# A change to a kernel

A Trainium2 kernel in raw Bass. Each change is traced through the code before it is run; then its result is given, and at the end why.

## The inputs

From the reference program:

~~~python
D_MODEL = 1024
BATCH = 1
SEQ = 512
DEPTH = 1
GRID_W = 64
CTX_LEN = 256
RET_HEADS = 4
RET_DK = 128
RET_DV = 128
RET_CHUNK = 128
WIN_HEADS = 8
WIN_KV_HEADS = 2
WIN_HEAD_DIM = 64
WINDOW = 128
WIN_BLOCK = 128
NA_HEADS = 8
NA_HEAD_DIM = 64
NA_ROWS_MAX = 8
NA_COLS = 16
N_EXPERTS = 16
EXPERT_HIDDEN = 1024
CAPACITY_FACTOR = 2
N_BRANCHES = 3
N_MOD = 6
ROPE_BASE = 10000.0
EPS = 1e-6
NEG_INF = -1e30
RET_QK = RET_HEADS * RET_DK
RET_V = RET_HEADS * RET_DV
WIN_Q = WIN_HEADS * WIN_HEAD_DIM
WIN_KV = WIN_KV_HEADS * WIN_HEAD_DIM
NA_W = NA_HEADS * NA_HEAD_DIM
IN_SPLITS = (('q_r', RET_QK), ('k_r', RET_QK), ('v_r', RET_V), ('g_r', RET_V),
             ('q_w', WIN_Q), ('k_w', WIN_KV), ('v_w', WIN_KV),
             ('q_n', NA_W), ('k_n', NA_W), ('v_n', NA_W),
             ('gates', N_BRANCHES * D_MODEL))
IN_COLS = 2 * RET_QK + 2 * RET_V + WIN_Q + 2 * WIN_KV + 3 * NA_W + N_BRANCHES * D_MODEL
KV_NAMES = ('k_r', 'v_r', 'k_w', 'v_w', 'k_n', 'v_n')
def setup_inputs(seed=0):
    out = dict(first_inputs(seed))
    for name, value in second_inputs(seed + 1).items():
        if name != "x":
            out[name + "_2"] = value
    return out
def setup_inputs(seed=0):
    import zlib
    import numpy as np
    out = dict(_drawn_inputs(seed))
    spreads = {}
    factors = {'b_mod': 2.985,
     'g_mix': 7.649,
     'g_ffn': 7.759,
     'ret_gn': 8.0,
     'win_sink': 8.0,
     'na_rpb': 8.0,
     'mla_q_norm_2': 8.0,
     'mla_kv_norm_2': 6.026,
     'gla_af_b_2': 5.416,
     'gla_ab_b_2': 5.725,
     'pool_scale_2': 4.481,
     'gla_af_w2_2': 3.973,
     'gla_ab_w2_2': 3.941,
     'gla_norm_2': 4.794}
    for name, (base, spread) in spreads.items():
        noise = np.random.default_rng([zlib.crc32(name.encode()), seed]).standard_normal(out[name].shape)
        drawn = base * np.exp(spread * noise) if base else spread * noise
        out[name] = jnp.asarray(drawn.astype(out[name].dtype))
    for name, factor in factors.items():
        out[name] = (out[name] * factor).astype(out[name].dtype)
    return out
~~~

## The kernel

This version passes the check below. Parts that the changes do not touch are left out, as marked.

~~~python
import concourse.bass as bass
from concourse import mybir
from contextlib import ExitStack
import numpy as np
P = 128
D = 1024
KT = D // P
CTX, SEQ = 256, 512
TOK = CTX + SEQ
TT = TOK // P
EPS = 1e-6
NE, CAP, FF = 16, 64, 1024
# ... lines 13 to 26 left out
LAYERS = (0, 1)
# ... lines 28 to 32 left out
def stream_plan():
    def cols(w, lead, name, c0, n):
        return [((name, t), w, lead, None, np.arange(c0 + t * P, c0 + t * P + P)) for t in range(n)]
# ... lines 36 to 41 left out
    def mod2(l, b):
        return rhs("mod_w_2", (l,), (("mod2", l), b), b * D, D, per=1)
# ... lines 44 to 55 left out
    for f in range(0, KT, 2):
        for b, w, rows in ((0, "w_ret", None), (1, "w_win", win_rows), (2, "w_na", None)):
            for g in (f, f + 1):
                c0 = B1["gates"] + b * D + g * P
# ... lines 60 to 75 stand in the diff
        small[0:16] = B2["af"] + np.arange(16)
        small[32:48] = B2["ab"] + np.arange(16)
        small[64:96] = B2["kr"] + np.arange(32)
        out.append((("small", l), w, (l,), None, small))
# ... lines 80 to 178 left out
        "t_count": np.broadcast_to(inv_count.reshape(1, -1), (P, 4 * TOK)).astype(f),
    }
# ... lines 181 to 186 stand in the diff
CHUNK_DECAYS_AT = (2, 1)
# ... lines 188 to 208 left out
def program(nc, dram, scratch, out):
# ... lines 210 to 227 left out
    with ExitStack() as ctx:
        def sbuf(name, cols):
            return ctx.enter_context(nc.sbuf_tensor(name, [P, cols], f32))
        with nc.sbuf_tensor("residual", [P, KT * TOK], f32) as R, nc.sbuf_tensor("hidden", [P, KT * TOK], f32) as H:
            R3, H3 = (a[:, :].rearrange("p (k t) -> p k t", k=KT) for a in (R, H))
# ... lines 233 to 235 left out
        with nc.sbuf_tensor("late_slots", [P, 4096], f32) as late:
# ... lines 237 to 245 left out
        with nc.sbuf_tensor("arena", [P, ARENA], f32) as arena:
            pass
        MRG = 9216
        with nc.sbuf_tensor("arena_head", [P, MRG + 8 * TOK], f32):
            with nc.sbuf_tensor("merged_low", [P, KT * TOK], f32r) as merged_low:
                pass
        arena_parts = ctx.enter_context(nc.sbuf_tensor("arena_parts", [P, ARENA], f32r))
        small = sbuf("small", 520)
        psum = ctx.enter_context(nc.psum_tensor("psum", [P, 8 * 512], f32))
        sems = {}
        def sem(name):
            if name not in sems:
                sems[name] = ctx.enter_context(nc.semaphore(name))
            return sems[name]
# ... lines 260 to 271 left out
        psum_full = sem("psum_full")
        group_no = {}
        def cols(*name):
            g = group_no[name]
            return psum[:, (g % 3) * 1024:(g % 3) * 1024 + 1024]
        def C(name, n=None):
            a, b = CCOL[name]
            return con[:, a:b]
        def Pm(name):
            a, b = PCOL[name]
            return par[:, a:b]
        def area(at, n):
            assert at + n <= ARENA, (at, n, ARENA)
            return arena[:, at:at + n]
        def split(ap, **kw):
            (k, v), = kw.items()
            return ap.rearrange(f"p ({k} n) -> p {k} n", **kw)
# ... lines 289 to 298 left out
        modA = split(small[:, 0:96], a=48)
        gmA = split(small[:, 96:112], a=KT)
        gmF = small[:, 112:120]
        cond = split(small[:, 120:136], a=KT)
# ... lines 303 to 308 stand in the diff
        rinv = small[:, 280:296]
        nsink = small[:, 296:304]
        lg = small[:, 304:312]
        lt1 = small[:, 312:320]
# ... lines 313 to 320 left out
        tick = small[:, 500:512]
        var = small[:, 436:460]
        rstd = small[:, 460:484]
        totals = {}
        class Eng:
# ... lines 326 to 330 left out
            def next(self, name, n=1):
                self.seen[name] = self.seen.get(name, 0) + n
                return sem(name), self.at(self.seen[name], name)
            def upto(self, name, total):
                self.seen[name] = max(total, self.seen.get(name, 0))
                return sem(name), self.at(total, name)
            def sig(self, name, n=1):
                self.made[name] = self.made.get(name, 0) + n
                self.last = (sem(name), self.made[name], name)
                return sem(name), n
            def read(self, *name):
                g = group_no[name]
                self.last = (psum_free[g % 3], g // 3 + 1, "slot")
                return psum_free[g % 3], 1
            def own(self):
                s, v, key = self.last
                return s, self.at(v, key)
            def written(self, *name):
                return psum_full, self.at(group_no[name] + 1, "groups")
            def taken(self, *name):
                g = group_no[name]
                return psum_free[g % 3], self.at(g // 3 + 1, "slot")
            def begin(self, it, per):
                self.it, self.per, self.start = it, per, (dict(self.seen), dict(self.made))
            def end(self, turns):
                seen, made = self.start
# ... lines 357 to 365 left out
        RET = 6144
# ... lines 367 to 396 left out
        mOUT = split(area(0, KT * TOK), a=KT)
# ... lines 398 to 421 left out
        modB = [split(Pm("bmod2" + str(l)), a=24) for l in LAYERS]
# ... lines 423 to 431 stand in the diff
        eHot = Hlo[:, :, :].rearrange("p k t -> p (k t)")[:, 0:4096].rearrange("p (t n) -> p t n", t=4)
        eHi, eLo = (split(arena_parts[:, at:at + 4096], a=4) for at in (XP, XP + 10240))
        ePG = split(arena_parts[:, XP + 4096:XP + 8192], a=PAIRS)
        eYhi, eYlo = arena_parts[:, XP + 8192:XP + 9216], arena_parts[:, XP + 9216:XP + 10240]
# ... lines 436 to 500 left out
        def _(pe):
            E = Eng(pe, "pe")
            state = dict(g=0, tile=0, owed=0, ended=0, token=0)
            def group(*name):
                g = state["g"]
                group_no[name] = g
                state["g"] += 1
                if g >= 3:
                    pe.wait_ge(psum_free[g % 3], E.at(g // 3, "slot"))
                return psum[:, (g % 3) * 1024:(g % 3) * 1024 + 1024]
            def mm(o, lhsT, rhs, start, stop):
                return nc.tensor.matmul(o, lhsT, rhs, start=start, stop=stop)
            def flip(o, a):
                return nc.tensor.transpose(o, a, C("ident")[0:a.shape[0], 0:a.shape[0]])
            def refill(ins):
                if state["owed"]:
                    ins.then_inc(sem("weights_used"), state["owed"])
                    state["owed"] = 0
# ... lines 519 to 563 left out
            def project_tokens(tiles, name):
                ps = [group(*name, p) for p in range(TT // 2)]
                for i, tile in enumerate(tiles):
# ... lines 567 to 578 left out
                    if i < len(tiles) - 1:
                        ins.then_inc(sem("token_tile_used"), 1)
                        state["token"] += 1
                        split_reader.append((sem("token_tile_used"), state["token"]))
# ... lines 583 to 589 stand in the diff
                for k in range(KT):
                    w = weights((name, b), k)
                    for g in range(4):
                        ins = mm(ps[32 * g:32 * g + 2, 0:256], c[:, k, :], w[:, g * 256:(g + 1) * 256],
                                 k == 0, k == KT - 1)
# ... lines 595 to 600 stand in the diff
                ps = group(name, "column", b)
                for f in range(KT):
                    ins = flip(ps[:, 2 * f:2 * f + 2], modRow[name, b][0:2, f * P:(f + 1) * P])
                    if free:
                        refill(ins)
                ins.then_inc(psum_full, 1)
            def token_sums(name, srcs, tiles):
                ps = group("stat", name)
                for i, src in enumerate(srcs):
                    for t in tiles:
# ... lines 611 to 616 stand in the diff
                    ins = mm(ps[:, t * P:(t + 1) * P], rstd[:, col + t:col + t + 1].to_broadcast([P, P]),
                             C("ident"), True, True)
                ins.then_inc(psum_full, 1)
            def statistics(name, tiles):
                pe.wait_ge(*E.next("squares_added", KT - 1))
                token_sums(name, [nRs], tiles)
                pe.wait_ge(*E.next("rstd_ready"))
                spread(name, 0, tiles)
# ... lines 625 to 629 left out
            def attention(name, score, value, pw):
# ... lines 631 to 639 left out
                def turn(i):
                    pe.wait_ge(*E.taken("S", name, i))
                    ps = group("T", name, i)
                    _, tiles = spans(name, us[i][2])
# ... lines 644 to 646 left out
                def outputs(m, part):
# ... lines 648 to 655 left out
                    _, tiles = spans(name, qi)
# ... lines 657 to 807 left out
            def win_score(ps, t, hh, qi):
                L, tiles = spans("win", qi)
# ... lines 810 to 848 left out
            pe.wait_ge(*E.next("retention_ready", 4))
# ... lines 850 to 855 stand in the diff
                pe.wait_ge(*E.next("ffn_hidden_ready"))
                for tt in range(4):
# ... lines 858 to 863 stand in the diff
                ps = group("HT", tt)
# ... lines 865 to 870 left out
            ps = group("affT")
            for tt in range(4):
# ... lines 873 to 880 stand in the diff
                ins = nc.tensor.transpose(ps[:, tt * NE:(tt + 1) * NE], eC[0:NE, tt * P:(tt + 1) * P],
                                          C("ident")[0:NE, 0:NE])
# ... lines 883 to 932 left out
            def pair(tag, named, j, following):
                g = state["g"] - 1
                def combine_step(e, k):
                    if e and k:
                        for f in range(k - 1, k if k < KT - 1 else KT):
                            if f == 0:
                                pe.wait_ge(psum_free[g % 3], E.at(g // 3 + 1, "slot"))
                            pe.wait_ge(*E.next("combined"))
                            for n, y in enumerate((eYhi, eYlo)):
                                ins = mm(psum[:, (6 + f % 2) * 512:(7 + f % 2) * 512], y[:, f * P:(f + 1) * P],
                                         arena_parts[:, bass.ds(j * SEQ + (XP + 4096 - SEQ), SEQ)], n == 0, n == 1)
                                if n == 0:
                                    refill(ins)
                            ins.then_inc(sem("combine_product"), 1)
                expert_product(tag, "exp_gate", named, eXE, after=combine_step)
                expert_product(tag, "exp_up", named, eXE)
# ... lines 949 to 954 stand in the diff
                    if f == 4:
# ... lines 956 to 968 left out
                    pe.wait_ge(sem("combined"), E.at(E.seen["combined"] + 1, "combined"))
# ... lines 970 to 1004 left out
            for q in range(4):
                ps = group("comb", q)
                for i in range(2):
                    f = 2 * q + i
                    for n, y in enumerate((eYhi, eYlo)):
# ... lines 1010 to 1029 stand in the diff
                    for t in range(2):
                        ps = group("decay", l, d, t)
                        for ci, (c0, n) in enumerate(ALL):
# ... lines 1033 to 1169 left out
                def mixing():
                    w = split(weights("pool_w", l)[:, 0:512], a=4)
                    for g in range(4):
                        pe.wait_ge(*E.next("pooled"))
                        ps = group("mixed", l, g)
                        for ci, (c0, n) in enumerate(own):
                            ins = mm(ps[:, ci * 512:ci * 512 + n], w[:, g, :], pO[:, g, c0:c0 + n], True, True)
                        ins.then_inc(psum_full, 1)
# ... lines 1178 to 1183 stand in the diff
            totals["groups"] = state["g"]
        @block.scalar
        def _(act):
            E = Eng(act, "act")
            act_ = nc.scalar.activation
            def square(src, k, view):
# ... lines 1190 to 1192 left out
                act_(view(dst), view(src[:, k, :]), ACT.Square).then_inc(*E.sig("squares_ready"))
                if k == KT - 1:
                    E.seen["squares_added"] += 3
            def squares(src, view=lambda a: a, before=None):
                for k in range(KT):
                    if before:
                        before(k)
                    square(src, k, view)
            def root(name, pick):
                act.wait_ge(*E.own())
                act_(tick[:, 7:8], C("eps"), ACT.Sqrt)
                act.wait_ge(*E.taken("stat", name))
                act_(pick(rstd), pick(var), ACT.Sqrt).then_inc(*E.sig("std_ready"))
            def pick_tokens(c0, n):
                return lambda a: a[:, c0:c0 + n]
# ... lines 1208 to 1225 left out
            def modulation_rows(name, b):
                act.wait_ge(*E.written(name, "row", b))
                ps = cols(name, "row", b)
                for g in range(4):
                    ins = act_(modRow[name, b][0:2, g * 256:(g + 1) * 256], ps[32 * g:32 * g + 2, 0:256], ACT.Copy)
                ins.then_inc(*E.read(name, "row", b))
# ... lines 1232 to 1248 left out
            def evac(name, dst, chunks=None, n=None, func=ACT.Copy, rows=(0, P), ahead=False, **kw):
# ... lines 1250 to 1253 left out
                src = ps[:, 0:n] if chunks is None else bank_view(ps, chunks)
                act_(dst, src, func, **kw).then_inc(*E.read(*name))
            def attention(name, pw, y, col0, sink=False, before=None):
# ... lines 1257 to 1259 left out
                def exps(i):
                    t, hh, qi = us[i]
                    L, _ = spans(name, qi)
# ... lines 1263 to 1409 left out
            act_(tick[:, 0:1], C("eps"), ACT.Copy).then_inc(*E.sig("act_stage_done"))
# ... lines 1411 to 1413 left out
            img = lambda a: a[:, CTX:TOK]
            for k in range(KT):
                if k < KT - 2:
                    high()
                act.wait_ge(*E.next("residual_ready"))
# ... lines 1419 to 1424 stand in the diff
            act.wait_ge(*E.next("pool_stage_done"))
# ... lines 1426 to 1433 left out
                ins.then_inc(*E.read("router", n))
# ... lines 1435 to 1441 stand in the diff
                for e in range(2):
                    rows = slice(64 * e, 64 * e + 64)
# ... lines 1444 to 1448 left out
            def pair(tag, following):
# ... lines 1450 to 1458 left out
                act_(eYhi, cols(tag, "exp_down"), ACT.Copy, scale=eGate).then_inc(*E.sig("expert_high"))
            with act.Fori(0, PAIRS - 1) as it:
# ... lines 1461 to 1480 stand in the diff
                act.wait_ge(*E.next("residual_saved", 16))
                shift_in(modB[l], 0, ALL)
# ... lines 1483 to 1534 left out
                def chunk_exps(c):
                    QI, QS, KS, _ = gChunk(c % 2)
# ... lines 1537 to 1545 left out
                for c in OWN_CHUNKS[l]:
# ... lines 1547 to 1555 left out
                    src = split(ps, b=2)[:, :, 0:256].rearrange("p b (t n) -> p t b n", t=2)
# ... lines 1557 to 1624 left out
        def _(dve):
            E = Eng(dve, "dve")
            V = nc.vector
            stt, tt_, ts_ = V.scalar_tensor_tensor, V.tensor_tensor, V.tensor_scalar
            def add_square(k, view=lambda a: a):
                dve.wait_ge(*E.next("squares_ready", 1 if k > 1 else 2))
                dve.wait_ge(*E.own())
                tt_(view(nRs), view(nRs), view(nSq[:, (k - 1) % 3, :]), ALU.add).then_inc(*E.sig("squares_added"))
            def add_squares(view=lambda a: a):
                for k in range(1, KT):
                    add_square(k, view)
# ... lines 1636 to 1638 left out
            def inverse_std(name, c0, n, size):
                dve.wait_ge(*E.written("stat", name))
                ps = cols("stat", name)
                ts_(var[:, c0:c0 + n], ps[:, c0:c0 + n], 1.0 / size, EPS, ALU.mult, ALU.add)\
                    .then_inc(*E.read("stat", name))
                inverse(c0, n)
            def spread_done(name):
                dve.wait_ge(*E.own())
                V.memset(tick[:, 3:4], 0.0).then_inc(*E.read("rstd", name))
# ... lines 1648 to 1654 left out
            def scale_and_part(name, gain):
                dve.wait_ge(*E.written("rstd", name))
                ps = cols("rstd", name)
                def low(k):
                    dve.wait_ge(*E.next("hidden_high"))
                    tt_(Hlo[:, k, :], H3[:, k, :], Hhi[:, k, :], ALU.subtract).then_inc(*E.sig("hidden_ready"))
                for k in range(KT):
                    stt(H3[:, k, 0:CTX], R3[:, k, 0:CTX], gain(k, 1), ps[:, 0:CTX], ALU.mult, ALU.mult)
                    stt(H3[:, k, CTX:TOK], R3[:, k, CTX:TOK], gain(k, 0), ps[:, CTX:TOK],
                        ALU.mult, ALU.mult).then_inc(*E.sig("scaled_ready"))
                    if k >= 2:
                        low(k - 2)
                spread_done(name)
                low(KT - 2)
                low(KT - 1)
# ... lines 1670 to 1684 left out
            def attention(name, pw, y, col0, sink=False):
# ... lines 1686 to 1688 left out
                def maxes(i):
                    t, hh, qi = us[i]
                    L, _ = spans(name, qi)
# ... lines 1692 to 1782 left out
            def modulation_add(name, b, mod, bias):
                dve.wait_ge(*E.written(name, "column", b))
                ps = cols(name, "column", b)
                tt_(mod[:, 8 * b:8 * b + 8, :], split(ps[:, 0:16], a=8), split(Pm(bias)[:, 16 * b:16 * b + 16], a=8),
                    ALU.add).then_inc(*E.read(name, "column", b))
                dve.wait_ge(*E.taken(name, "column", b))
            def gained(gm, mod, gain):
                stt(gm, mod[:, 8:16, :], 1.0, split(Pm(gain), a=KT), ALU.add, ALU.mult).then_inc(*E.sig("dve_step"))
                dve.wait_ge(*E.own())
# ... lines 1792 to 1797 stand in the diff
            tt_(lg, lt2, lt1, ALU.subtract).then_inc(*E.sig("dve_step"))
            dve.wait_ge(*E.own())
            ts_(lg[:, 4:8], lg[:, 4:8], -1.0, None, ALU.mult).then_inc(*E.sig("dve_step"))
# ... lines 1801 to 1879 left out
            V.tensor_copy(wKb[64:128, :], wK[64:128, :]).then_inc(*E.sig("dve_step"))
# ... lines 1881 to 1895 left out
            img = lambda a: a[:, CTX:TOK]
# ... lines 1897 to 1904 left out
                V.tensor_copy(tick[:, 4:5], R3[:, f, TOK - 1:TOK]).then_inc(*E.sig("residual_ready"))
# ... lines 1906 to 1935 left out
            for n in range(CAP // 8):
# ... lines 1937 to 1939 left out
                V.match_replace(b, top8[0:NE, :], a, -1.0).then_inc(*E.sig("dve_step"))
                dve.wait_ge(*E.own())
            ts_(eM[0:NE, :], eW[0:NE, (CAP // 8) % 2, :], 0.0, None, ALU.is_lt).then_inc(*E.sig("dve_step"))
            dve.wait_ge(*E.own())
            V.memset(eA[0:NE, :], 1.0).then_inc(*E.sig("dve_step"))
            dve.wait_ge(*E.own())
            V.tensor_tensor_scan(eC[0:NE, :], eA[0:NE, :], eM[0:NE, :], 0.0, ALU.mult, ALU.add).then_inc(*E.sig("dve_step"))
            dve.wait_ge(*E.own())
            tt_(eC[0:NE, :], eC[0:NE, :], eM[0:NE, :], ALU.mult).then_inc(*E.sig("dve_step"))
# ... lines 1949 to 1954 stand in the diff
            dve.wait_ge(*E.taken("pos"))
            slots = C("slots").unsqueeze(1).to_broadcast([P, NE, CAP])
# ... lines 1957 to 1971 left out
            set_gates()
# ... lines 1973 to 1980 stand in the diff
                dve.wait_ge(*E.own())
                V.tensor_copy(tick[:, 6:7], ps[:, 0:1]).then_inc(*E.read(*n))
            def pair(tag, following):
                for f in range(KT):
                    dve.wait_ge(*E.next("combine_product"))
                    stt(R3[:, f, CTX:TOK], psum[:, (6 + f % 2) * 512:(7 + f % 2) * 512], modA[:, 40 + f, 0:1],
                        R3[:, f, CTX:TOK], ALU.mult, ALU.add).then_inc(*E.sig("combined"))
                dve.wait_ge(*E.taken(tag, "exp_gate"))
                dve.wait_ge(*E.written(tag, "exp_up"))
                ps = cols(tag, "exp_up")
# ... lines 1991 to 1996 stand in the diff
                    .then_inc(*E.sig("hidden_first"))
# ... lines 1998 to 2013 left out
            for q in range(4):
                dve.wait_ge(*E.written("comb", q))
                ps = cols("comb", q)
                for i in range(2):
# ... lines 2018 to 2020 left out
                    if i == 0:
                        ins.then_inc(*E.sig("residual_ready"))
                    else:
# ... lines 2024 to 2041 stand in the diff
            for l in LAYERS:
# ... lines 2043 to 2062 stand in the diff
                        dve.wait_ge(*E.next("decay_abs"))
                        dve.wait_ge(*E.written("decay", l, d, t))
                        ps = cols("decay", l, d, t)
                        bias = Pm(("afb", "abb")[d] + L)[:, t:t + 1]
                        ts_(tok_view(gLM[:, 2 * d + t, :], ALL), bank_view(ps, ALL), bias, 0.0,
                                   ALU.add, ALU.min).then_inc(*E.read("decay", l, d, t))
# ... lines 2069 to 2076 left out
                        ins = V.tensor_tensor_scan(gB[:, a, sl], C("ones"), gLM[:, a, sl], 0.0,
                                                   ALU.mult, ALU.add)
# ... lines 2079 to 2096 left out
                def chunk_exponents(c):
                    QI, QS, KS, _ = gChunk(c % 2)
# ... lines 2099 to 2176 left out
                V.tensor_copy(v, ps[:, q0:q0 + qn]).then_inc(*E.sig("dve_step"))
# ... lines 2178 to 2249 left out
                def mixing():
                    for g in range(4):
# ... lines 2252 to 2255 left out
                        stt(y, bank_view(ps, own), Pm("pscale" + L)[:, g:g + 1], y, ALU.mult, ALU.mult).then_inc(*E.read("mixed", l, g))
# ... lines 2257 to 2262 stand in the diff
                ps = cols("rstd", ("post", l))
                for k in range(KT):
                    if l == 0:
                        stt(mOUT[:, k, 0:CTX], mOUT[:, k, 0:CTX], pgB[:, k, 1:2], ps[:, 0:CTX],
                            ALU.mult, ALU.mult)
# ... lines 2268 to 2273 stand in the diff
            G_ = nc.gpsimd
            pool.dma_start(par[:, :], dram["params"]).then_inc(sem("params_loaded"), 16)
            pool.dma_start(con[:, :], dram["consts"]).then_inc(sem("consts_loaded"), 16)
            pool.dma_start(R3, dram["acts"]).then_inc(sem("residual_loaded"), 16)
            pool.dma_start(rTab, dram["t_ret"]).then_inc(sem("ret_tables_loaded"), 16)
# ... lines 2279 to 2311 left out
            pool.dma_start(R3[:, :, CTX:TOK], dram["acts"][:, :, CTX:TOK]).then_inc(sem("residual_reloaded"), 16)
            pool.dma_start(R3[:, :, 0:CTX], dram["ctx2"]).then_inc(sem("ctx2_loaded"), 16)
            low(6)
            pool.wait_ge(*E.own())
            G_.memset(tick[:, 2:3], 0.0).then_inc(*E.sig("pool_stage_done"))
            pool.wait_ge(*E.next("act_stage_done"))
# ... lines 2318 to 2329 stand in the diff
                pool.wait_ge(*E.next("act_stage_done"))
                pool.wait_ge(*E.next("dve_stage_done"))
                pool.dma_start(area(MW, 1024), dram["t_mla"]).then_inc(sem("mla_tables_loaded"), 16)
                low(2)
                pool.wait_ge(*E.own())
                G_.memset(tick[:, 2:3], 0.0).then_inc(*E.sig("pool_stage_done"))
                pool.wait_ge(*E.next("act_stage_done"))
                pool.wait_ge(*E.next("dve_stage_done"))
                pool.dma_start(pCnt, dram["t_count"]).then_inc(sem("counts_loaded"), 16)
# ... lines 2339 to 2371 left out
                    ins.then_inc(*E.sig("pooled"))
# ... lines 2373 to 2383 stand in the diff
        @block.sync
        def _(sp):
            def load(u, s, used=None):
                if used is not None:
                    sp.wait_ge(sem("weights_used"), used)
                sp.dma_start(slot(s), dram["weights"][u, :, :]).then_inc(loaded[s], 16)
# ... lines 2390 to 2405 left out
            sp.wait_ge(sem("assigned"), 1)
# ... lines 2407 to 2412 left out
            for i in range(NSLOT):
                s = (e1 + i) % NSLOT
# ... lines 2415 to 2421 stand in the diff
                sp.wait_ge(loaded[s], 16 * slot_turns[s])
def tiled(a):
    return a.reshape(-1, P, a.shape[1]).transpose(1, 0, 2).reshape(P, -1)
# ... lines 2425 to 2427 left out
    for i, (name, w, lead, rows, cols) in enumerate(plan):
# ... lines 2429 to 2444 left out
def pack_params(x):
# ... lines 2446 to 2448 left out
    both = lambda a, b: np.stack([col(a), col(b)], 2).reshape(P, -1)
# ... lines 2450 to 2466 left out
def kernel(**inputs):
# ... lines 2468 to 2483 left out
    dram = {k[3:]: nc.dram_tensor(k, v.shape, f32, kind="ExternalInput").ap() for k, v in arrays.items()}
    out = nc.dram_tensor("out_x", (P, KT, SEQ), f32, kind="ExternalOutput").ap()
    dram["spill"] = nc.dram_tensor("spilled_projections", (FILLERS, P, TOK), f32, kind="Internal").ap()
    dram["values"] = nc.dram_tensor("neighbourhood_values", (SEQ, 512), f32, kind="Internal").ap()
    scratch = nc.dram_tensor("saved_residual", (P, KT, TOK), f32, kind="Internal").ap()
# ... lines 2489 to 2491 left out
~~~

## The check

Each version is built for the chip and then run in the instruction-level simulator with its race detector on. The run must end, and the outputs must be finite and agree with the reference within bounds. A version can fail by a data race, a semaphore race, a deadlock, NaN or inf, wrong values, a read of memory that it has not written, or a refusal by the build. The simulator fills memory that was never written with NaN and refuses most reads of bytes that still belong to an earlier tile.

## Change 1, to the kernel above

~~~diff
--- before.py
+++ after.py
@@ -60,16 +60,15 @@
                 out.append((("gate", b, g), "w_in", (0,), None, np.arange(c0, c0 + P)))
             out.append((("branch", b, f), w, (0,), rows, np.arange(f * P, f * P + 2 * P)))
     out += cols("w_out", (0,), "w_out", 0, KT)
-    out += mod2(0, 2)
+    out += mod2(0, 2) + mod2(1, 0)
     for j in range(PAIRS):
         for kind in ("exp_gate", "exp_up", "exp_down"):
             both = [rhs("w_" + kind, (0, 2 * j + e), (kind, j, e), 0, FF, per=1) for e in (0, 1)]
             out += [tile for k in range(KT) for tile in (both[0][k], both[1][k])]
-    out += mod2(1, 0) + mod2(1, 1)
     for l in LAYERS:
         w = "w_in_2"
         if l == 1:
-            out += mod2(1, 2)
+            out += mod2(1, 1) + mod2(1, 2)
         out += cols(w, (l,), ("gq", l), B2["gq"], 2) + cols(w, (l,), ("gk", l), B2["gk"], 2)
         out += rhs(w, (l,), ("gv", l), B2["gv"], 512)
         small = np.full(P, -1)
@@ -181,6 +180,7 @@
 GRID_ROWS, GRID_COLS = 8, 64
 IMG_CHUNKS = ((0, CTX), (CTX, SEQ))
 FILLERS = 13
+POOL_ADDS = 5
 FILL_DECAYS = (5, 8)
 FILL_KEYS = (1, 0)
 FILL_STATES = 2
@@ -303,6 +303,10 @@
         cond2 = split(small[:, 136:152], a=KT)
         gmB = split(small[:, 200:216], a=KT)
         pgB = split(small[:, 216:232], a=KT)
+        finalSquared = split(small[:, 152:168], a=KT)
+        gmC = small[:, 168:176]
+        rFinal = small[:, 176:180]
+        scaled = small[:, 180:184]
         negmax = small[:, 232:248]
         sums = small[:, 248:264]
         esink = small[:, 264:280]
@@ -423,9 +427,12 @@
         modRow = {("mod1", b): area(D * b if b < 2 else RET + 19200, D) for b in range(6)}
         modRow.update({(("mod2", 0), 0): area(WIN + 11008, D), (("mod2", 0), 1): area(AT2, D),
                        (("mod2", 0), 2): area(RET + 19200, D)})
-        modRow.update({(("mod2", 1), b): area(D * b, D) for b in range(3)})
+        modRow.update({(("mod2", 1), b): area(RET + 19200, D) for b in range(3)})
         nSq = split(area(ARENA - 4 * TOK, 3 * TOK), a=3)
         nRs = area(ARENA - TOK, TOK)
+        iSq = split(area(10240, KT * SEQ), a=KT)
+        cSq = split(H[:, 4096:4096 + KT * CTX], a=KT)
+        rSqs = split(area(12288, KT * TOK), a=KT)
         def attn_area(at):
             return split(area(at, 2 * TOK), a=2), split(area(at + 2 * TOK, 4 * TOK), a=4)
         XP = 0
@@ -583,7 +590,7 @@
                     else:
                         split_reader.append((psum_full, state["g"]))
                     done()
-            def modulation_sums(name, b, c):
+            def modulation_sums(name, b, c, each=lambda k: None):
                 ps = group(name, "row", b)
                 if state["owed"] and (name, b) != ("mod1", 1):
                     refill(mm(ps[0:2, 512:513], C("ident")[:, 0:2], C("ident")[:, 0:1], True, True))
@@ -595,6 +602,7 @@
                         if g == 0:
                             refill(ins)
                     done()
+                    each(k)
                 ins.then_inc(psum_full, 1)
             def modulation_turn(name, b, free=True):
                 pe.wait_ge(*E.taken(name, "row", b))
@@ -611,6 +619,13 @@
                         at = i * TT + t
                         ins = mm(ps[:, at:at + 1], src[:, t * P:(t + 1) * P], C("ones")[:, 0:1], True, True)
                 ins.then_inc(psum_full, 1)
+            def add_up(ps, k, src, tiles, weight, first=True):
+                for i, t in enumerate(tiles):
+                    n = weight.shape[1]
+                    ins = mm(ps[:, i * n:(i + 1) * n], src[:, k, t * P:(t + 1) * P], weight,
+                             k == 0 and i == 0, k == KT - 1 and i == len(tiles) - 1)
+                if k == KT - 1:
+                    ins.then_inc(psum_full, 1)
             def spread(name, col, tiles):
                 ps = group("rstd", name)
                 for t in tiles:
@@ -850,6 +865,7 @@
             merge(0, IMG, [split(Y, a=4) for Y in (YA, YB, YC)], (), src0=CTX)
             w_out(0, lambda f: ("w_out", f), IMG)
             statistics("ffn", range(2, TT))
+            modulation_sums(("mod2", 0), 2, cond2)
             pe.wait_ge(*E.next("router_loaded", 16))
             ps = [group("router", n) for n in range(2)]
             for k in range(KT):
@@ -858,6 +874,7 @@
                     at = (tt % 2) * 512
                     ins = mm(ps[tt // 2][:, at:at + NE], H3[:, k, CTX + tt * P:CTX + (tt + 1) * P], eWR[:, k, :],
                              k == 0, k == KT - 1)
+                    refill(ins)
                     if k == KT - 1 and tt % 2:
                         ins.then_inc(psum_full, 1)
             def hidden_turn(tt):
@@ -873,8 +890,9 @@
                 ins = flip(ps[0:NE, tt * P:(tt + 1) * P], aff[:, tt, :])
             ins.then_inc(psum_full, 1)
             hidden_turn(3)
-            modulation_sums(("mod2", 0), 2, cond2)
-            modulation_turn(("mod2", 0), 2, free=False)
+            modulation_turn(("mod2", 0), 2)
+            modulation_sums(("mod2", 1), 0, cond2)
+            modulation_turn(("mod2", 1), 0, free=False)
             pe.wait_ge(*E.next("slots_ready"))
             ps = group("pos")
             for tt in range(4):
@@ -949,6 +967,11 @@
                 if following is not None:
                     pe.wait_ge(*E.next("selected"))
                     gather(tag, eSel)
+                else:
+                    pe.wait_ge(*E.next("context_squares", KT))
+                    ps = group("stat", "context")
+                    for k in range(KT):
+                        add_up(ps, k, cSq, range(2), C("ones")[:, 0:1])
                 pe.wait_ge(*E.next("expert_hidden"))
                 ps = group(tag, "HF")
                 for f in range(KT):
@@ -1010,20 +1033,34 @@
                         ins = mm(ps[:, i * 512:(i + 1) * 512], y[:, f * P:(f + 1) * P], ePG[:, PAIRS - 1, :],
                                  n == 0, n == 1)
                 ins.then_inc(psum_full, 1)
-            modulation_sums(("mod2", 1), 0, cond2)
-            statistics("final", range(2, TT))
+            ps = group("stat", ("pre", 0))
+            for k in range(KT):
+                pe.wait_ge(*E.next("norm_squares"))
+                add_up(ps, k, iSq, range(4), finalSquared[:, k, :])
+            pe.wait_ge(*E.next("rstd_ready"))
+            spread(("pre", 0), 0, range(TT))
             for l in LAYERS:
                 own = ALL if l == 0 else IMG
-                modulation_sums(("mod2", 1), 1 + l, cond2)
-                statistics(("pre", l), range(TT))
+                if l == 1:
+                    modulation_sums(("mod2", 1), 1, cond2)
+                    modulation_turn(("mod2", 1), 1)
+                    opened = []
+                    def residual_sums(k):
+                        if k == 0:
+                            opened.append(group("stat", ("pre", 1)))
+                        pe.wait_ge(*E.next("norm_squares"))
+                        add_up(opened[0], k, rSqs, range(TT), C("ones")[:, 0:1])
+                    modulation_sums(("mod2", 1), 2, cond2, each=residual_sums)
+                    pe.wait_ge(*E.next("rstd_ready"))
+                    spread(("pre", 1), 0, range(TT))
                 for t in range(2):
                     project_tile((("gq", l), t), ("gq", l, t), own, first=t == 0)
                 for t in range(2):
                     project_tile((("gk", l), t), ("gk", l, t), ALL)
                 project_tokens([(("gv", l), i) for i in range(4)], ("gv", l))
                 project_tile(("small", l), ("small", l), ALL)
-                for b in range(2) if l == 0 else (2,):
-                    modulation_turn(("mod2", 1), b)
+                if l == 1:
+                    modulation_turn(("mod2", 1), 2)
                 w2 = weights("decay_w2", l)
                 pe.wait_ge(*E.taken("small", l))
                 for d in range(2):
@@ -1178,6 +1215,12 @@
                     done()
                     pe.wait_ge(*E.next("branches_ready", 4))
                 merge(("l", l), own, [YM, YP, YG], (l,), mixing=mixing)
+                if l == 0:
+                    ps = group("rstd", "final")
+                    for t in range(4):
+                        ins = mm(ps[:, t * P:(t + 1) * P], rFinal[:, t:t + 1].to_broadcast([P, P]), C("ident"),
+                                 True, True)
+                    ins.then_inc(psum_full, 1)
                 w_out(("l", l), lambda f: (("w_out", l), f), own)
                 statistics(("post", l), OWN_CHUNKS[l])
             assert state["tile"] == len(plan) and len(split_reader) == len(split_tiles)
@@ -1419,6 +1462,7 @@
                 square(R3, k, img)
             root("ffn", pick_tokens(2, 4))
             shift_in(modA, 24, IMG, parted=False)
+            modulation_rows(("mod2", 0), 2)
             act.wait_ge(*E.own())
             act_(tick[:, 0:1], C("eps"), ACT.Copy).then_inc(*E.sig("act_stage_done"))
             act.wait_ge(*E.next("dve_stage_done"))
@@ -1435,7 +1479,7 @@
             for tt in range(4):
                 act.wait_ge(*E.written("HT", tt))
                 act_(eHi[:, tt, :], cols("HT", tt), ACT.Copy).then_inc(*E.sig("turned_high"))
-            modulation_rows(("mod2", 0), 2)
+            modulation_rows(("mod2", 1), 0)
             evac(("first", "XE"), eXT, n=1024)
             def take_gates():
                 act.wait_ge(*E.next("pair_gates"))
@@ -1461,20 +1505,26 @@
                 E.begin(it, {"groups": 6, "slot": 2, "pair_gates": 1, "gate_set": 1})
                 pair("loop", it + 1)
                 E.end(PAIRS - 1)
+            act.wait_ge(*E.next("ctx2_loaded", 16))
+            for k in range(KT):
+                act_(cSq[:, k, :], R3[:, k, 0:CTX], ACT.Square).then_inc(*E.sig("context_squares"))
             pair("last", None)
-            squares(R3, img, before=lambda k: act.wait_ge(*E.next("residual_ready")))
-            root("final", pick_tokens(2, 4))
-            modulation_rows(("mod2", 1), 0)
+            for k in range(KT):
+                act.wait_ge(*E.next("residual_ready"))
+                act_(iSq[:, k, :], img(R3[:, k, :]), ACT.Square).then_inc(*E.sig("norm_squares"))
             for l in LAYERS:
                 own = ALL if l == 0 else IMG
                 view = (lambda a: a) if l == 0 else img
+                if l == 1:
+                    modulation_rows(("mod2", 1), 1)
+                    for k in range(KT):
+                        act.wait_ge(*E.next("residual_updated" if k < POOL_ADDS else "residual_updated_late"))
+                        act_(rSqs[:, k, :], R3[:, k, :], ACT.Square).then_inc(*E.sig("norm_squares"))
+                    modulation_rows(("mod2", 1), 2)
+                root(("pre", l), pick_tokens(0, TT))
                 if l == 0:
-                    act.wait_ge(*E.next("ctx2_loaded", 16))
-                    squares(R3, before=lambda k: act.wait_ge(*E.next("residual_ready")))
-                else:
-                    squares(R3, before=lambda k: act.wait_ge(*E.next("residual_updated")))
-                modulation_rows(("mod2", 1), 1 + l)
-                root(("pre", l), pick_tokens(0, TT))
+                    act.wait_ge(*E.next("second_variances"))
+                    act_(rstd[:, 8:12], var[:, 2:6], ACT.Sqrt).then_inc(*E.sig("std_ready"))
                 high_again()
                 high()
                 high()
@@ -1792,6 +1842,9 @@
             dve.wait_ge(*E.next("params_loaded", 16))
             dve.wait_ge(*E.next("consts_loaded", 16))
             ts_(nsink, Pm("sink"), -1.0, None, ALU.mult)
+            V.memset(finalSquared[:, :, 0:1], 1.0)
+            by_feature = lambda a: a.rearrange("p (a b) -> p a b", b=1)
+            tt_(finalSquared[:, :, 1:2], by_feature(Pm("gfinal")), by_feature(Pm("gfinal")), ALU.mult)
             dve.wait_ge(*E.next("decay_ln"))
             ts_(lt2, Pm("decay"), 0.0, None, ALU.min).then_inc(*E.sig("dve_step"))
             dve.wait_ge(*E.own())
@@ -1949,6 +2002,7 @@
             dve.wait_ge(*E.own())
             V.tensor_scalar_add(eC[0:NE, :], eC[0:NE, :], -1.0).then_inc(*E.sig("slots_ready"))
             modulation_add(("mod2", 0), 2, modB[0], "bmod20")
+            modulation_add(("mod2", 1), 0, modB[1], "bmod21")
             dve.wait_ge(*E.written("pos"))
             ps = cols("pos")
             V.tensor_copy(posn, split(ps[:, 0:4 * NE], a=4)).then_inc(*E.read("pos"))
@@ -1973,8 +2027,9 @@
             slots_turned(1)
             tokens("first", "XT")
             slots_turned(3)
-            for y in (eYhi, eYlo):
-                V.memset(y.bitcast(f32), 0.0).then_inc(*E.sig("combined"))
+            V.memset(eYhi.bitcast(f32), 0.0)
+            V.memset(eYlo.bitcast(f32), 0.0).then_inc(*E.sig("combined"))
+            V.memset(tick[:, 8:9], 0.0).then_inc(*E.sig("combined"))
             for n in [k for k in group_no if k[0] == "pad"]:
                 dve.wait_ge(*E.written(*n))
                 ps = cols(*n)
@@ -1991,6 +2046,10 @@
                 tt_(eHID[:, 0:512], eSG[:, 0:512], ps[:, 0:512], ALU.mult).then_inc(*E.sig("expert_hidden"))
                 tt_(eHID[:, 512:1024], eSG[:, 512:1024], ps[:, 512:1024], ALU.mult)\
                     .then_inc(*E.read(tag, "exp_up"))
+                if not following:
+                    dve.wait_ge(*E.written("stat", "context"))
+                    ts_(var[:, 0:2], cols("stat", "context")[:, 0:2], 1.0 / D, EPS, ALU.mult, ALU.add)\
+                        .then_inc(*E.read("stat", "context"))
                 dve.wait_ge(*E.next("hidden_turned"))
                 ps = cols(tag, "HF")
                 V.tensor_copy(eHF[:, 0:4, :].rearrange("p a n -> p (a n)"), ps[:, 0:512])\
@@ -2024,18 +2083,30 @@
                         ins.then_inc(*E.read("comb", q))
                         dve.wait_ge(*E.taken("comb", q))
                         V.tensor_copy(tick[:, 4:5], R3[:, f, TOK - 1:TOK]).then_inc(*E.sig("residual_ready"))
-                if q >= 2:
-                    add_square(2 * q - 3, img)
-                    add_square(2 * q - 2, img)
-            for k in range(KT - 3, KT):
-                add_square(k, img)
-            inverse_std("final", 2, 4, D)
-            dve.wait_ge(*E.written("rstd", "final"))
-            ps = cols("rstd", "final")
-            for k in range(KT):
-                stt(R3[:, k, CTX:TOK], R3[:, k, CTX:TOK], Pm("gfinal")[:, k:k + 1], ps[:, CTX:TOK],
-                    ALU.mult, ALU.mult).then_inc(*E.sig("residual_ready"))
-            spread_done("final")
+            gained(gmB, modB[0], "pre0")
+            tt_(by_feature(gmC), gmB[:, :, 0:1], by_feature(Pm("gfinal")), ALU.mult).then_inc(*E.sig("dve_step"))
+            dve.wait_ge(*E.own())
+            dve.wait_ge(*E.written("stat", ("pre", 0)))
+            both = split(cols("stat", ("pre", 0))[:, 0:8], a=4)
+            by_tile = lambda a: a.rearrange("p (a b) -> p a b", b=1)
+            V.tensor_copy(by_tile(scaled), both[:, :, 1:2])
+            ts_(by_tile(var[:, 2:6]), both[:, :, 0:1], 1.0 / D, EPS, ALU.mult, ALU.add)\
+                .then_inc(*E.read("stat", ("pre", 0)))
+            dve.wait_ge(*E.taken("stat", ("pre", 0)))
+            dve.wait_ge(*E.next("std_ready"))
+            V.reciprocal(rstd[:, 0:6], rstd[:, 0:6]).then_inc(*E.sig("dve_step"))
+            dve.wait_ge(*E.own())
+            tt_(scaled, scaled, rstd[:, 2:6], ALU.mult).then_inc(*E.sig("dve_step"))
+            dve.wait_ge(*E.own())
+            tt_(scaled, scaled, rstd[:, 2:6], ALU.mult).then_inc(*E.sig("dve_step"))
+            dve.wait_ge(*E.own())
+            ts_(var[:, 2:6], scaled, 1.0 / D, EPS, ALU.mult, ALU.add).then_inc(*E.sig("second_variances"))
+            V.tensor_copy(rFinal, rstd[:, 2:6]).then_inc(*E.sig("dve_step"))
+            dve.wait_ge(*E.own())
+            dve.wait_ge(*E.next("std_ready"))
+            V.reciprocal(rstd[:, 8:12], rstd[:, 8:12]).then_inc(*E.sig("dve_step"))
+            dve.wait_ge(*E.own())
+            tt_(rstd[:, 2:6], rFinal, rstd[:, 8:12], ALU.mult).then_inc(*E.sig("rstd_ready"))
             def post_gain(l):
                 tt_(pgB, modB[l][:, 16:24, :], split(Pm("post" + str(l)), a=KT), ALU.mult).then_inc(*E.sig("dve_step"))
                 dve.wait_ge(*E.own())
@@ -2043,20 +2114,18 @@
                 own = ALL if l == 0 else IMG
                 view = (lambda a: a) if l == 0 else (lambda a: a[:, CTX:TOK])
                 L = str(l)
-                gained(gmB, modB[l], "pre" + L)
                 if l == 0:
                     post_gain(l)
-                if l == 0:
                     dve.wait_ge(*E.next("ctx2_loaded", 16))
-                    dve.wait_ge(*E.next("residual_ready", 3 * KT))
-                add_squares()
-                inverse_std(("pre", l), 0, TT, D)
-                if l == 1:
-                    dve.wait_ge(*E.next("residual_updated", KT))
-                scale_and_part(("pre", l), lambda k, c: gmB[:, k, c:c + 1])
-                for b in range(2) if l == 0 else (2,):
-                    modulation_add(("mod2", 1), b, modB[1], "bmod21")
-                if l == 1:
+                    dve.wait_ge(*E.next("residual_ready", 2 * KT))
+                    scale_and_part(("pre", l), lambda k, c: gmB[:, k, 1:2] if c else gmC[:, k:k + 1])
+                else:
+                    modulation_add(("mod2", 1), 1, modB[1], "bmod21")
+                    gained(gmB, modB[l], "pre" + L)
+                    inverse_std(("pre", l), 0, TT, D)
+                    dve.wait_ge(*E.next("residual_updated", POOL_ADDS))
+                    scale_and_part(("pre", l), lambda k, c: gmB[:, k, c:c + 1])
+                    modulation_add(("mod2", 1), 2, modB[1], "bmod21")
                     post_gain(l)
                 for d in range(2):
                     for t in range(2):
@@ -2257,6 +2326,14 @@
                     dve.wait_ge(*E.taken("mixed", l, 3))
                     V.tensor_copy(tick[:, 5:6], YP[:, 3, TOK - 1:TOK]).then_inc(*E.sig("branches_ready", 4))
                 merge(("l", l), own, mixing)
+                dve.wait_ge(*E.next("residual_reloaded", 32 - 16 * l))
+                if l == 0:
+                    dve.wait_ge(*E.written("rstd", "final"))
+                    ps = cols("rstd", "final")
+                    for k in range(KT):
+                        stt(R3[:, k, CTX:TOK], R3[:, k, CTX:TOK], Pm("gfinal")[:, k:k + 1], ps[:, 0:SEQ],
+                            ALU.mult, ALU.mult)
+                    spread_done("final")
                 add_squares(view)
                 inverse_std(("post", l), *((0, TT) if l == 0 else (2, 4)), D)
                 dve.wait_ge(*E.written("rstd", ("post", l)))
@@ -2268,6 +2345,11 @@
                     stt(mOUT[:, k, CTX:TOK], mOUT[:, k, CTX:TOK], pgB[:, k, 0:1], ps[:, CTX:TOK],
                         ALU.mult, ALU.mult).then_inc(*E.sig("update_ready"))
                 spread_done(("post", l))
+                dve.wait_ge(sem("update_ready"), E.made["update_ready"])
+                for k in range(POOL_ADDS, KT):
+                    tt_(view(R3[:, k, :]), view(R3[:, k, :]), view(mOUT[:, k, :]), ALU.add)\
+                        .then_inc(*E.sig("residual_updated_late"))
+                dve.wait_ge(*E.own())
         @block.gpsimd
         def _(pool):
             E = Eng(pool, "pool")
@@ -2318,12 +2400,14 @@
             pool.wait_ge(*E.next("dve_stage_done"))
             pool.dma_start(eWR, dram["router"]).then_inc(sem("router_loaded"), 16)
             for l in LAYERS:
+                kept = slice(CTX, TOK) if l == 0 else slice(0, TOK)
                 if l == 0:
                     pool.wait_ge(*E.next("ctx2_loaded", 16))
-                    pool.wait_ge(*E.next("residual_ready", 3 * KT))
+                    pool.wait_ge(*E.next("residual_ready", 2 * KT))
                 else:
                     pool.wait_ge(*E.own())
-                pool.dma_start(scratch, R3).then_inc(sem("residual_saved"), 16)
+                    pool.wait_ge(*E.next("residual_updated_late", KT - POOL_ADDS))
+                pool.dma_start(scratch[:, :, kept], R3[:, :, kept]).then_inc(sem("residual_saved"), 16)
                 low(24)
                 pool.wait_ge(*E.own())
                 G_.memset(tick[:, 2:3], 0.0).then_inc(*E.sig("pool_stage_done"))
@@ -2373,11 +2457,13 @@
                 low(21 + 4 * len(parted(("l", l))))
                 pool.wait_ge(*E.written("gate", ("l", l), 2, KT - 1))
                 pool.wait_ge(*E.next("residual_saved", 16))
-                pool.dma_start(R3, scratch).then_inc(sem("residual_reloaded"), 16)
+                pool.dma_start(R3[:, :, kept], scratch[:, :, kept]).then_inc(sem("residual_reloaded"), 16)
+                if l == 0:
+                    pool.dma_start(R3[:, :, 0:CTX], dram["ctx2"]).then_inc(sem("residual_reloaded"), 16)
                 low(6)
-                pool.wait_ge(sem("residual_reloaded"), 16 * (l + 2))
-                for k in range(KT):
-                    pool.wait_ge(*E.next("update_ready"))
+                pool.wait_ge(sem("residual_reloaded"), 16 * (l + 3))
+                for k in range(POOL_ADDS):
+                    pool.wait_ge(*E.upto("update_ready", KT * l + k + 1))
                     v = slice(0, TOK) if l == 0 else slice(CTX, TOK)
                     G_.tensor_tensor(R3[:, k, v], R3[:, k, v], mOUT[:, k, v], ALU.add)\
                         .then_inc(*E.sig("residual_updated"))
@@ -2415,7 +2501,9 @@
                 load(e1 + i, s, e1 - per + expert_order.index(s) + 1)
             in_turn(e1 + NSLOT, loads)
             for k in range(KT):
-                sp.wait_ge(sem("residual_updated"), KT + k + 1)
+                late = k >= POOL_ADDS
+                sp.wait_ge(sem("residual_updated_late" if late else "residual_updated"),
+                           KT - POOL_ADDS + k - POOL_ADDS + 1 if late else POOL_ADDS + k + 1)
                 sp.dma_start(out[:, k, :], R3[:, k, CTX:TOK]).then_inc(sem("output_written"), 16)
             sp.wait_ge(sem("output_written"), 16 * KT)
             for s in range(NSLOT + EXTRA):
~~~

### Trace

**Step 1. Hunks in order.**
- Plan: mod2(1,0) moves before the experts and mod2(1,1) to layer 1.
- `POOL_ADDS = 5`. New `small` views cover columns 152..184.
- `modRow` for mod2 1 moves to `area(25344, 1024)`. New areas are `iSq` 10240..14336, `cSq` H 4096..6144 and `rSqs` 12288..18432.
- PE: `each` callback, `add_up`, moved modulation sums, router `refill`, context sums in the last pair, rewritten pre-norm statistics, group `("rstd","final")`.
- ACT: moved row copies, the three square buffers, and a second Sqrt into `rstd[:, 8:12]`.
- DVE: `finalSquared`, composed norm, changed `combined` memsets, final scaling after the reload, late adds for k = 5..7.
- Pool: partial save and reload, an extra ctx2 DMA, five adds. Sync: split output waits.

**Step 2. Does the weight stream match PE order?** The plan gives w_out, mod2(0,2), mod2(1,0), experts, layer 0, then mod2(1,1), mod2(1,2), layer 1. PE calls `modulation_sums` for (0,2) before the router and (1,0) before "pos". For l = 1 it calls b = 1 and b = 2 before gq. The orders agree. The expert start moves by 8 tiles. Sync works with `e1 % NSLOT`, and the rest of that bookkeeping is left out.

**Step 3. PSUM ring before the experts.** Call the ffn stat group g. Then rstd is g+1, row(0,2) g+2, routers g+3 and g+4, HT0 g+5. HT0 needs row(0,2) freed; ACT's `modulation_rows(("mod2", 0), 2)` does that before `act_stage_done`, and PE produced the row before waiting for `router_loaded`. There is no cycle.

Later come column(0,2) a, row(1,0) a+1, column(1,0) a+2, pos a+3. Pos needs column(0,2) freed, which DVE does right after `slots_ready`. The pads that align the loop are built in lines left out.

**Step 4. Shared row buffer 25344..26368.** Can ACT overwrite row(0,2) before its transposes finish? ACT waits `E.written` for row(1,0). TensorE matmuls complete in program order, and the column(0,2) transposes precede that group. Rows (1,1) and (1,2) have the same separation. Row(1,2) now lives through the gq, gk, gv and small projections; their destinations are left out, so overlap there cannot be excluded from the page.

**Step 5. Written bits in `add_up`.** The start flag is set only at k = 0, i = 0. For `iSq`, n = 2 and columns are 0:2 to 6:8 of one bank. As the Trainium skill says of PSUM, the first start clears the whole bank's bits, and writes without it overwrite where the bit is clear. At k = 0, tiles 1..3 overwrite; at k = 1 and k = 7 all accumulate. A start per tile would also have cleared its neighbours' bits, which this avoids. Context uses columns 0 and 1, and `rSqs` columns 0..5.

**Step 6. Interleaved groups at l = 1.** Is `psum_full` incremented in group order? Row(1,2) is opened first and stat second. At k = 7 the row's g = 3 matmul is issued, then `each(7)` issues the stat matmuls. The later `ins.then_inc(psum_full, 1)` uses the local `ins`, the row matmul, so the row increments first. Ring: row(1,1) b, column b+1, row(1,2) b+2, stat b+3, rstd b+4, gq b+5. ACT frees b, DVE frees b+1 by its first `modulation_add`, and ACT frees b+2 after the squares. PE's eight `norm_squares` waits depend on ACT, which has already copied row(1,1).

**Step 7. Context squares.** ACT writes `cSq` from R3 context after `ctx2_loaded`; PE waits for all eight. `eHot` stops at column 4096 of `Hlo`, and `cSq` starts at 4096 of H. The remaining uses of H are left out. In the last pair gate is p, up p+1, context p+2 and HF p+3. DVE frees gate and up, then context, before its HF wait. DVE tests `not following` where PE tests `is not None`; the DVE call arguments are unseen.

**Step 8. `iSq` over `eLo`.** Both are 10240..14336. ACT writes k only after `residual_ready` of the final combine, after PE passed the last gather. Neither `ePG` nor `eYhi`/`eYlo` (4096..10240) is touched.

**Step 9. Composed norm.** Column 0 sums x² and column 1 sums x²g². ACT's first Sqrt covers var 0..5, with 0..1 from context. DVE waits `std_ready`, inverts, multiplies `scaled` by the inverse twice, and writes var 2..5 after ACT's read. `second_variances` orders the second Sqrt. `rFinal` keeps the first inverse and rstd 2..5 becomes the product. `gmC = gmB * gfinal` supplies the gains, so image hidden equals x·rF·gf·r2·gmB. Context uses `gmB[:, k, 1:2]`. The algebra holds, with a wait between each dependent pair. `gmB` is formed from b = 1, added earlier for both layers.

**Step 10. Counters.** `residual_ready` is now 8 + 8 = 16, matching `2 * KT` on DVE and Pool. `combined` still receives two initial increments, the first on the second memset, which follows `eYhi` in the strict FIFO. The removed `squares_added` rounds leave all three engines together.

**Step 11. Save and reload.** Layer 0 saves the unnormalised image. `residual_reloaded` goes 16, then two DMAs to 48, then 64. Pool waits `16 * (l + 3)`, giving 48 and 64. DVE's `next(32 - 16 * l)` gives those values if it earlier consumed 16; that line is left out, though its first-block residual work needs such a wait. 48 is the full total, so partial completions of two DMAs cannot satisfy it.

**Step 12. Final scaling.** Group final occupies f; the third w_out group needs it freed. DVE frees it after the reload, and Pool's reload depends on the last gate group and not on w_out. No cycle. The stts carry no increment, and `spread_done` waits for an older signal. Does its memset release PSUM too early? The Trainium skill says VectorE is strict FIFO, with DRAIN between ops, so its completion follows the stts. `add_square` then waits on that memset before the late adds.

**Step 13. Updates.** Pool adds k = 0..4 and DVE 5..7, after `update_ready` 8 or 16. ACT uses the matching semaphores. Sync waits 6..10 on `residual_updated`; late waits are 3+5-5+1 = 4, then 5 and 6. All equal the second-layer totals. Pool's layer-1 save follows its own adds and three late increments. `rSqs` overlaps `merged_low`, but an update exists only after the post statistics, hence after w_out.

**Step 14. Weighing.** No fault is established. The riskiest new access is DVE's in-place image scaling of R3 after two reload DMAs, closed by `dve.wait_ge(*E.next("residual_reloaded", 32 - 16 * l))`. Residual risk lies in unseen arena overlaps with the moved row buffer. The forecast is a pass.

Verdict before the run: it passes the check (chance of passing: 75 in 100).

### Result

The version passed the check. It also gave the right result on a Trainium2 chip.

## Why change 1 passed

A near version failed with a data race:

~~~text
RaceCondition: Single-core race (core 0)
WRITE(arena) without proper synchronization with prior op READ(arena) which is Pool instruction #316, but this WRITE is only synchronized with Pool instructions through #315.
Prior Instruction I-19474 :  PL TensorTensor wait:S[update_ready]>=6 out=[dt.float32@residual_set+256:[[6144, 128], [1, 512]]] in=[dt.float32@residual_set+256:[[6144, 128], [1, 512]], dt.float32@arena_set+256:[[26507, 128], [1, 512]]] op=AluOpType.add  update:S[residual_updated]++1
[cut]
~~~

From that version to this one:

~~~diff
--- before.py
+++ after.py
@@ -2464,5 +2464,5 @@
                 pool.wait_ge(sem("residual_reloaded"), 16 * (l + 3))
                 for k in range(POOL_ADDS):
-                    pool.wait_ge(*E.next("update_ready"))
+                    pool.wait_ge(*E.upto("update_ready", KT * l + k + 1))
                     v = slice(0, TOK) if l == 0 else slice(CTX, TOK)
                     G_.tensor_tensor(R3[:, k, v], R3[:, k, v], mOUT[:, k, v], ALU.add)\
~~~

Pool now adds only k = 0..4, yet DVE still signals `update_ready` for all `KT` = 8 tiles per layer. That is where the near version broke, since Pool's count and the semaphore's count drift apart.

The near version used `E.next("update_ready")`. In layer 0 it waits for 1..5. Layer 1 continues with 6..10, though layer 0 already raises the semaphore to 8. The message shows `wait:S[update_ready]>=6` on a TensorTensor whose slices start 256 columns in, as layer 1's image slice at k = 0 does. That wait was met by layer 0's sixth increment, so Pool's read of `mOUT` was not tied to layer 1's scaling. The checker found a WRITE of the arena ordered only through Pool #315, while the read is #316. The writer is not named; likely it is DVE's layer-1 `stt` into `mOUT`, or an earlier write of those bytes.

This version waits for `KT * l + k + 1`: 1..5, then 9..13. Value 9 is layer 1's first tile, and each later value names its own tile. DVE's late adds wait for `E.made["update_ready"]`, 8 and then 16. The rule, that a wait must count increments its engine skipped, comes from the code; the message shows the cost.

The trace in hindsight. The forecast was right, but the deciding place was only brushed. Step 13 covers it and never quotes `E.upto("update_ready", KT * l + k + 1)`.

Step 13 is false where it says "Pool adds k = 0..4 and DVE 5..7, after `update_ready` 8 or 16": only DVE waits for 8 and 16, while Pool waits for 1..5 and 9..13. The skipped three increments per layer were not considered.

Step 7 is false where it says "DVE frees gate and up": in `pair` DVE only waits for the gate group with `dve.wait_ge(*E.taken(tag, "exp_gate"))`, and the group it releases there is `exp_up`. Its conclusion about the HF wait does not change, since that wait comes after the gate has been freed.

Step 14 names the reload wait as the riskiest access, not this one. Steps 2, 3, 4, 7 and 11 leaned on left-out lines; the pass settles the row buffer overlap, the DVE `following` argument and the reload count for the simulator, and the chip run gave the right result.

To carry over. When a loop is cut so that an engine consumes fewer increments than are made per layer, recompute its wait values for the second layer and check that the first layer's leftover increments cannot meet them.
